# A change to a kernel

A Trainium2 kernel in raw Bass. Each change is traced through the code before it is run; then its result is given, and at the end why.

## The inputs

From the reference program:

~~~python
D_MODEL = 1024
BATCH = 1
SEQ = 1024
DEPTH = 1
GRID_W = 64
CTX_LEN = 256
D_MIX = D_MODEL
F_WIDTH = D_MIX // 4
N_FGROUPS = 4
FGROUP_DIM = F_WIDTH // N_FGROUPS
SSD_WIDTH = D_MIX - F_WIDTH
SSD_HEAD_DIM = 64
SSD_HEADS = SSD_WIDTH // SSD_HEAD_DIM
SSD_GROUPS = 4
HEADS_PER_GROUP = SSD_HEADS // SSD_GROUPS
D_STATE = 128
BC_WIDTH = SSD_GROUPS * D_STATE
CONV_DIM = SSD_WIDTH + 2 * BC_WIDTH
D_CONV = 7
CHUNK = 128
XBC_OFF = F_WIDTH + SSD_WIDTH
IN_WIDTH = XBC_OFF + CONV_DIM + 2 * SSD_HEADS
D_FF = -(-8 * D_MODEL // (3 * 256)) * 256
N_MOD = 6
EPS = 1e-6
DEPTH_2 = 2
N_MIXERS = 2
N_ATTN_LAYERS = (DEPTH_2 + 1) // 2
N_POOL_LAYERS = DEPTH_2 // 2
N_HEADS = 16
QK_NOPE_DIM = 64
QK_ROPE_DIM = 32
V_HEAD_DIM = 64
Q_LORA_RANK = 256
KV_LORA_RANK = 128
ROPE_THETA = 10000.0
Q_BLOCK = 128
POOL_WINDOWS = (2, 4, 8, 16)
N_POOL_GROUPS = 4
POOL_GROUP_DIM = D_MODEL // N_POOL_GROUPS
N_EXPERT_GROUPS = 8
EXPERTS_PER_GROUP = 8
TOP_K_IN_GROUP = 2
D_EXPERT = 256
LN_EPS = 1e-5
def setup_inputs(seed=0):
    out = dict(first_inputs(seed))
    for name, value in second_inputs(seed + 1).items():
        if name != "x":
            out[name + "_2"] = value
    return out
def setup_inputs(seed=0):
    import zlib
    import numpy as np
    out = dict(_drawn_inputs(seed))
    spreads = {}
    factors = {'ctx': 3.363,
     'b_ada': 2.746,
     'conv_b': 6.462,
     'd_skip': 7.714,
     'mla_q_norm_2': 8.0,
     'mla_kv_norm_2': 8.0,
     'pool_b_2': 3.255,
     'moe_b_grp_2': 21.82,
     'moe_b_exp_2': 24.087}
    for name, (base, spread) in spreads.items():
        noise = np.random.default_rng([zlib.crc32(name.encode()), seed]).standard_normal(out[name].shape)
        drawn = base * np.exp(spread * noise) if base else spread * noise
        out[name] = __import__('jax').numpy.asarray(drawn.astype(out[name].dtype))
    for name, factor in factors.items():
        out[name] = (out[name] * factor).astype(out[name].dtype)
    return out
~~~

## The kernel

This version passes the check below. Parts that the changes do not touch are left out, as marked.

~~~python
from contextlib import ExitStack
import numpy as np
import concourse.bass as bass
from concourse import mybir
F32 = mybir.dt.float32
F32R = mybir.dt.float32r
I32 = mybir.dt.int32
U32 = mybir.dt.uint32
BF16 = mybir.dt.bfloat16
ALU = mybir.AluOpType
ACT = mybir.ActivationFunctionType
AX = mybir.AxisListType
ds = bass.ds
P = 128
L = 1024
D = 1024
LC = 256
NT = L // P
NTC = LC // P
# ... lines 20 to 23 left out
HD = 64
NH = 12
NG = 4
HPG = NH // NG
# ... lines 28 to 49 left out
TURNS = (10, 11, 0, 12, 1, 13, 2, 14, 3, 4, 5, 6, 7, 8, 9, 15)
# ... lines 51 to 58 left out
C_ID, C_UP, C_LO, C_SUP, C_NEG, C_IOTA, C_TOK, C_CB, C_SB, C_FREQ = 0, 128, 256, 384, 512, 640, 768, 784, 912, 1040
# ... lines 60 to 67 left out
COL_GSSD, COL_QN, COL_KVN, COL_CB, COL_LN = 32, 38, 40, 41, 41 + NCV
# ... lines 69 to 111 left out
        back = i[None] - i[:, None]
# ... lines 113 to 120 left out
def modulation(nc, K, A):
    NTT = NT + NTC
    with ExitStack() as ctx:
        def sb(n, s, d=F32):
            return ctx.enter_context(nc.sbuf_tensor("ada_" + n, s, d))
# ... lines 126 to 133 left out
        mm, ev, tr, ok = K.sem("ada_mm"), K.sem("ada_ev"), K.sem("ada_tr"), K.sem("ada_ok")
# ... lines 135 to 140 left out
        with nc.Block() as block:
# ... lines 142 to 163 left out
            def _(pe):
# ... lines 165 to 178 left out
                last.then_inc(tr, 1)
# ... lines 180 to 193 left out
            def _(dve):
# ... lines 195 to 205 left out
                dve.wait_ge(tr, 1)
# ... lines 207 to 214 left out
def normed_to_feature_major(nc, K, tag, norm, jobs):
# ... lines 216 to 218 left out
    tr, ev_v, ev_a = K.sem(tag + "_tr"), K.sem(tag + "_ev_v"), K.sem(tag + "_ev_a")
    def bank(g):
        return K.ps[g % NBK]
    with nc.Block() as block:
        @block.scalar
        def _(act):
            for g, (k, t0, t, n, dst, A_, B_) in enumerate(groups):
                if g % 2 == 1:
                    act.wait_ge(tr, g + 1)
                    act.activation(dst[:, k, t * P:(t + n) * P], bank(g)[:, 0:n * P], ACT.Identity,
                                   scale=A_[:, k:k + 1], bias=B_[:, k:k + 1]).then_inc(ev_a, 1)
        @block.vector
        def _(dve):
            for g, (k, t0, t, n, dst, A_, B_) in enumerate(groups):
                if g % 2 == 0:
                    dve.wait_ge(tr, g + 1)
                    dve.tensor_scalar(dst[:, k, t * P:(t + n) * P], bank(g)[:, 0:n * P],
                                      A_[:, k:k + 1], B_[:, k:k + 1], ALU.mult, ALU.add).then_inc(ev_v, 1)
        @block.tensor
        def _(pe):
            for g, (k, t0, t, n, dst, A_, B_) in enumerate(groups):
                if g >= NBK:
                    pe.wait_ge(ev_v if g % 2 == 0 else ev_a, (g - NBK) // 2 + 1)
# ... lines 242 to 244 left out
                last.then_inc(tr, 1)
def projection_weights(K):
    flat = K.XF[:, :, :].rearrange("p a b -> p (a b)")
    K.wz = flat[:, 0:6 * L].rearrange("p (k n) -> p k n", k=KD)
    K.wu = flat[:, 6 * L:8 * L].rearrange("p (k n) -> p k n", k=KD)
    K.late = [flat[:, 10 * L:12 * L], flat[:, 12 * L:14 * L]]
    K.z_in, K.u_in, K.dt_in, K.g_in = (K.sem("pj_" + n) for n in ("z_in", "u_in", "dt_in", "g_in"))
# ... lines 252 to 258 left out
def projections(nc, K, A):
    w_dram = A["w_in"][0].rearrange("(k p) n -> p k n", p=P)
    XF, XFc, HT, HTc, ZT = K.XF, K.XFc, K.HT, K.HTc, K.ZT
    V = XF[:, 10:14, :].rearrange("p a b -> p (a b)").rearrange("p (t n) -> p t n", n=512)
    HH, HHc, HL, HLc = K.HH, K.HHc, K.HL, K.HLc
    ps = K.ps
# ... lines 265 to 267 left out
    with ExitStack() as ctx:
        def sb(n, s, d=F32):
            return ctx.enter_context(nc.sbuf_tensor("pj_" + n, s, d))
# ... lines 271 to 302 left out
        b_in, l_mm, l_ev, l_tr, l_br, l_bv = (K.sem("pj_l" + n) for n in ("bin", "mm", "ev", "tr", "br", "bv"))
        l_in = [K.sem(f"pj_lin{s}") for s in range(2)]
        modT, l_ok, one = sb("modT", [P, 16]), K.sem("pj_lok"), sb("one", [P, P])
        ident = K.cst[:, C_ID:C_ID + P]
        GATES = [(K.G1, 0, 1, 0, 6), (K.G1, 1, 1, 1, 7), (K.G2, 0, 2, 2, 6), (K.G2, 1, 2, 3, 7)]
        with nc.Block() as block:
            @block.sync
            def _(sp):
                def store_gate(n):
                    c, w = Z[n // NT]
                    sp.wait_ge(z_ev, n + 1)
                    sp.dma_start(K.zrow[:, n % NT, c:c + w], gate[n % 2][:, 0:w]).then_inc(z_out[n % 2], 16)
# ... lines 315 to 317 left out
                sp.dma_start(K.dskip[:, :], A["d_skip"].to_broadcast([P, NH])).then_inc(s_in, 16)
# ... lines 319 to 514 left out
            def _(pool):
                pool.memset(dT, 0.0).then_inc(dt_zero, 1)
                pool.memset(one[:, :], 1.0).then_inc(zero, 1)
# ... lines 518 to 523 left out
            def _(dve):
# ... lines 525 to 567 left out
                for n, (G, h, r, j, bank) in enumerate(GATES):
# ... lines 569 to 609 left out
def ssd(nc, K, A):
    XF, XFc, TOK, ps, cst = K.XF, K.XFc, K.TOK, K.ps, K.cst
    Y = XF[:, 0:6, :].rearrange("p a b -> p (a b)").rearrange("p (t n) -> p t n", n=SW)
    K.Y = Y
    ident = cst[:, C_ID:C_ID + P]
    xfc = XFc[:, :, :].rearrange("p a b -> p (a b)")
    NTT = NT + NTC
    fwd = [NT + c for c in range(NTC)] + list(range(NT))
    bwd = [NT + c for c in reversed(range(NTC))] + list(reversed(range(NT)))
    units = [(d, (fwd, bwd)[d][i]) for i in range(NTT) for d in range(2)]
    NU, NUC = len(units), 2 * NTC
    turns = [(NT + c, c) for c in range(NTC)] + [(t, t) for t in range(NTC, NT)] + [(t, t) for t in range(NTC)]
    def slot(t):
        return t - NT if t >= NT else t
    with ExitStack() as ctx:
        def sb(n, s, d=F32):
# ... lines 626 to 642 stand in the diff
            return a[:, t, d * NH:(d + 1) * NH].unsqueeze(2).to_broadcast([P, NH, n])
        def xi(u):
            return u - NUC
        K.v_back, K.z_back = K.sem("sd_vback"), K.sem("sd_zback")
        with nc.Block() as block:
# ... lines 648 to 654 stand in the diff
                    t, sl = turns[n]
                    if n >= 2:
                        pe.wait_ge(ev_a, n - 1)
                        pe.wait_ge(ev_v, n - 1)
                    for f in range(10):
                        last = pe.transpose(ps[3 * (n % 2) + f // 4][:, (f % 4) * P:(f % 4 + 1) * P], feat(t, f), ident)
# ... lines 661 to 679 stand in the diff
                    if u >= 1:
                        pe.wait_ge(st_v, u)
                    for g in range(NG):
                        last = pe.matmul(ps[6 + g // 2][:, (g % 2) * 192:(g % 2) * 192 + 192], TOK[:, slot(t), SW + g * P:SW + (g + 1) * P],
                                         XW[u % 2][:, :, :].rearrange("p h e -> p (h e)")[:, g * 192:(g + 1) * 192], start=True, stop=True)
                    last.then_inc(st_mm, 1)
                    if u < NUC:
                        return
                    pe.wait_ge(st_v, u - 1)
                    if xi(u) >= 1:
                        pe.wait_ge(yo_v, xi(u))
                    for g in range(NG):
                        last = pe.matmul(ps[4 + g // 2][:, (g % 2) * 192:(g % 2) * 192 + 192], feat(t, 10 + g),
                                         Hs[d][:, g * 192:(g + 1) * 192], start=True, stop=True)
                    last.then_inc(yo_mm, 1)
                    pe.wait_ge(m_ok, xi(u) + 1)
                    pe.wait_ge(xd_ok, xi(u) + 1)
# ... lines 697 to 703 stand in the diff
                pe.wait_ge(pre, 5)
                pe.wait_ge(one, 1)
# ... lines 706 to 711 stand in the diff
                    to_tokens(n)
                pe.wait_ge(ev_a, NTT)
                pe.wait_ge(ev_v, NTT)
                for u in range(NUC, NU + 1):
                    if u < NU:
                        stage_a(u)
                    if u > NUC:
                        stage_b(u - 1)
            @block.scalar
            def _(act):
                act.activation(W[:, 0, :], K.alog[:, :], ACT.Exp).then_inc(pre_a, 1)
                act.wait_ge(pre, 2)
                act.activation(ecs[:, :, :], dA[:, :, :], ACT.Exp)
                act.drain()
                act.activation(ecs[:, :, :], ecs[:, :, :], ACT.Ln, bias=1.0).then_inc(pre_a, 1)
                def to_tokens(n):
                    act.wait_ge(tr, n + 1)
                    for b in range(2):
                        last = act.activation(TOK[:, turns[n][1], b * 512:(b + 1) * 512], ps[3 * (n % 2) + b][:, :], ACT.Copy)
                    last.then_inc(ev_a, 1)
                for n in range(NT):
                    to_tokens(n)
                act.wait_ge(ready, 2)
                act.activation(ecs[:, :, :], cs[:, :, :], ACT.Exp)
                act.activation(W[:, :, :], W[:, :, :], ACT.Exp)
                act.activation(Eend[:, :, :], Eend[:, :, :], ACT.Exp).then_inc(pre_a, 1)
# ... lines 738 to 747 stand in the diff
                for d in range(2):
                    last = pool.memset(Hs[d][:, :], 0.0)
                pool.drain()
# ... lines 751 to 768 stand in the diff
                    h3 = Hs[d][:, :].rearrange("p (h e) -> p h e", e=HD)
                    pool.tensor_tensor(h3, h3, per_head(Eend, d, t, HD), ALU.mult).then_inc(dec, 1)
                    if u >= NUC:
                        pool.wait_ge(yo_v, xi(u) + 1)
                        pool.wait_ge(yd_v, xi(u) + 1)
                        pool.tensor_tensor(Y[:, t, :], Y[:, t, :], tmp[:, :], ALU.add).then_inc(y2, 1)
            @block.vector
            def _(dve):
                n24 = [P, NTT, 24]
                dve.tensor_tensor(dt[:, :, :], K.dtr[:, :, :], K.dtb[:, :].unsqueeze(1).to_broadcast(n24), ALU.add).then_inc(pre, 1)
                dve.wait_ge(pre, 1)
                dve.scalar_tensor_tensor(out=dA[:, :, :], in0=dt[:, :, :], scalar=-1.0, in1=dt[:, :, :],
                                         op0=ALU.mult, op1=ALU.min).then_inc(pre, 1)
                dve.wait_ge(pre, 2)
                dve.tensor_single_scalar(dt[:, :, :], dt[:, :, :], 0.0, ALU.max).then_inc(pre, 1)
                dve.wait_ge(pre_a, 2)
                dve.wait_ge(pre, 3)
                dve.tensor_tensor(dt[:, :, :], dt[:, :, :], ecs[:, :, :], ALU.add).then_inc(pre, 1)
                dve.wait_ge(pre, 4)
                dve.scalar_tensor_tensor(out=dA[:, :, :], in0=dt[:, :, :], scalar=-1.0,
                                         in1=W[:, 0, :].unsqueeze(1).to_broadcast(n24), op0=ALU.mult, op1=ALU.mult).then_inc(pre, 1)
                def to_tokens(n):
                    dve.wait_ge(tr, n + 1)
                    dve.tensor_copy(TOK[:, turns[n][1], 1024:1280], ps[3 * (n % 2) + 2][:, 0:256]).then_inc(ev_v, 1)
                for n in range(NT):
                    to_tokens(n)
                dve.wait_ge(csmm, 1)
# ... lines 796 to 817 stand in the diff
                    dve.wait_ge(dec, u + 1)
                    for b in range(2):
                        last = dve.tensor_tensor(Hs[d][:, b * 384:(b + 1) * 384], ps[6 + b][:, 0:384], Hs[d][:, b * 384:(b + 1) * 384], ALU.add)
                    last.then_inc(st_v, 1)
                def stage_b(u):
                    d, t = units[u]
# ... lines 824 to 830 stand in the diff
                        dve.wait_ge(y2, xi(u))
                    for b in range(2):
                        last = dve.tensor_tensor(tmp[:, b * 384:(b + 1) * 384].rearrange("p (h e) -> p h e", e=HD),
                                                 ps[4 + b][:, 0:384].rearrange("p (h e) -> p h e", e=HD),
                                                 ecs[:, t, d * NH + 6 * b:d * NH + 6 * b + 6].unsqueeze(2).to_broadcast([P, 6, HD]), ALU.mult)
                    last.then_inc(yo_v, 1)
                    state(u)
                    dve.wait_ge(yd_mm, xi(u) + 1)
                    for b in range(2):
                        last = dve.tensor_tensor(Y[:, t, b * 384:(b + 1) * 384], ps[2 + b][:, 0:384], Y[:, t, b * 384:(b + 1) * 384], ALU.add)
                    last.then_inc(yd_v, 1)
                for u in range(NUC):
# ... lines 843 to 845 left out
                dve.wait_ge(ev_a, NTT)
                for t in range(NT):
                    last = dve.tensor_tensor(Y[:, t, :].rearrange("p (h e) -> p h e", e=HD), TOK[:, t, 0:SW].rearrange("p (h e) -> p h e", e=HD),
                                             K.dskip[:, :].unsqueeze(2).to_broadcast([P, NH, HD]), ALU.mult)
                last.then_inc(ready, 1)
                for u in range(NUC, NU + 1):
                    if u < NU:
                        stage_a(u)
                    if u > NUC:
                        stage_b(u - 1)
def mixer_output(nc, K, A):
    Y, ZT, V, HT, X, ps = K.Y, K.ZT, K.V, K.HT, K.X, K.ps
# ... lines 858 to 860 left out
    with ExitStack() as ctx:
        def sb(n, s, d=F32):
            return ctx.enter_context(nc.sbuf_tensor("mo_" + n, s, d))
# ... lines 864 to 877 left out
        (wo_in, four, gat, sq, sqd, rt, inv, nrm, tr, eva, evv, f_ev, mm, cpy, sq2, var2, rt2, fin, addd) = (K.sem("mo_" + n) for n in (
            "woin", "four", "gat", "sq", "sqd", "rt", "inv", "nrm", "tr", "eva", "evv", "fev", "mm", "cpy", "sq2", "var2", "rt2", "fin", "addd"))
        dft_dram = A["dft"].rearrange("e (t p) c k -> (e t) p (c k)", p=P)
        K.x_out = [K.sem(f"mo_xout{t}") for t in range(NT)]
        with nc.Block() as block:
# ... lines 883 to 900 left out
            def _(pe):
# ... lines 902 to 910 left out
                for g in range(2 * NJ):
                    j, half = g // 2, g % 2
                    if g >= 4:
                        pe.wait_ge(eva if g % 2 == 0 else evv, (g - 4) // 2 + 1)
# ... lines 915 to 917 left out
                    last.then_inc(tr, 1)
                pe.wait_ge(f_ev, 4)
                pe.wait_ge(eva, NJ)
                pe.wait_ge(evv, NJ)
# ... lines 922 to 945 left out
            def _(act):
# ... lines 947 to 955 left out
                def split(n):
# ... lines 957 to 961 left out
                    if k >= 2:
                        act.wait_ge(eva if q == 0 else evv, k - 1)
# ... lines 964 to 975 left out
                for g in range(0, 2 * NJ, 2):
                    act.wait_ge(tr, g + 1)
                    act.activation(HT[:, 2 + g // 2, 0:512], ps[4 + g % 4][:, :], ACT.Identity,
                                   scale=K.cols[:, COL_GSSD + g // 2:COL_GSSD + g // 2 + 1], bias=0.0).then_inc(eva, 1)
# ... lines 980 to 1001 left out
            def _(dve):
                dve.wait_ge(K.z_back, 16)
                for t in range(NT):
                    dve.tensor_tensor(Y[:, t, :], Y[:, t, :], ZT[:, t, :], ALU.mult).then_inc(gat, 1)
# ... lines 1006 to 1012 left out
                def split(n):
# ... lines 1014 to 1018 left out
                    if q == 1 and k >= 2:
                        dve.wait_ge(evv, k - 1)
                    dve.tensor_tensor(w_lo[n % 4], wo[:, k, :], w_hi[n % 4].bitcast(F32), ALU.subtract)
                    dve.tensor_tensor(m_lo[n % 4], HT[:, k, q * 512:(q + 1) * 512], m_hi[n % 4].bitcast(F32), ALU.subtract).then_inc(s_lo, 1)
                for g in range(1, 2 * NJ, 2):
                    if g in (5, 7):
                        split((g - 5) // 2)
                    dve.wait_ge(tr, g + 1)
                    dve.tensor_scalar(HT[:, 2 + g // 2, 512:1024], ps[4 + g % 4][:, :],
                                      K.cols[:, COL_GSSD + g // 2:COL_GSSD + g // 2 + 1], None, ALU.mult).then_inc(evv, 1)
# ... lines 1029 to 1070 left out
def gate_up(nc, K, A, xreg, xreg_r):
    ps, X = K.ps, K.X
# ... lines 1073 to 1075 left out
    with ExitStack() as ctx:
        def sb(n, s, d=F32):
            return ctx.enter_context(nc.sbuf_tensor("gu_" + n, s, d))
# ... lines 1079 to 1107 left out
        K.gu_silud = silud
# ... lines 1109 to 1128 left out
        with nc.Block() as block:
# ... lines 1130 to 1156 left out
            def _(pe):
                keep_busy(pe, K, 7, 2)
                def turn(g):
# ... lines 1160 to 1165 left out
                    last.then_inc(tr, 1)
# ... lines 1167 to 1198 left out
            def _(act):
                act.wait_ge(var, 1)
                act.activation(rs[:, :], ss[:, :], ACT.Sqrt).then_inc(root, 1)
                def evict(g):
                    k, h = tile_group(g)
                    act.wait_ge(tr, g + 1)
                    act.activation(hi[g // 4][:, k % 4, :], turned_bank(g), ACT.Identity, scale=K.A2[:, k:k + 1],
                                   bias=K.B2[:, k:k + 1]).then_inc(b_hi, 1)
                    if g // 4 != 1:
                        act.activation(full_of(g), turned_bank(g), ACT.Identity, scale=K.A2[:, k:k + 1], bias=K.B2[:, k:k + 1]).then_inc(full, 1)
# ... lines 1209 to 1214 left out
                def split(u, i):
# ... lines 1216 to 1219 left out
                    elif u == 0 and i == 2:
                        act.wait_ge(tr, 16)
# ... lines 1222 to 1398 left out
    K.dn_raw = [xreg[:, 6 * D + s * D:6 * D + (s + 1) * D].rearrange("p (a n) -> p a n", n=512) for s in (2, 3, 0, 1)]
    K.dn_in = [K.sem(f"dn_r{s}") for s in range(NRAW)]
# ... lines 1401 to 1412 left out
    ps, X = K.ps, K.X
# ... lines 1414 to 1417 left out
        def sb(n, s, d=F32):
            return ctx.enter_context(nc.sbuf_tensor("dn_" + n, s, d))
        ops = [sb(f"op{s}", [P, 4, 512], F32R) for s in range(NSLOT)]
        raw = K.dn_raw
        K.dn_extra = extra = sb("extra", [P, NRAW, 512])
# ... lines 1423 to 1601 left out
def first_block(nc, K, A, lasting):
    K.midrow = nc.dram_tensor("midrow", [P, 7, NPAIR, 512], F32).ap()
    with ExitStack() as ctx, ExitStack() as x_ctx, ExitStack() as h_ctx:
        def right(stack, n, s, d=F32, line=32):
            return stack.enter_context(nc.sbuf_tensor(n, s, d, side="right", align_bytes=line))
        K.x_ss = right(ctx, "x_ss", [P, NT])
        K.G1, K.G2 = right(ctx, "G1", [P, D], line=LINE), right(ctx, "G2", [P, D])
# ... lines 1609 to 1611 left out
        K.HH = [h.rearrange("p (k n) -> p k n", k=KD) for h in half]
        K.HHc = high[:, KD * 512:KD * 512 + KD * LC].rearrange("p (k n) -> p k n", k=KD)
        xreg = right(x_ctx, "x1", [P, 10 * D])
        K.XC = xreg[:, :].rearrange("p (t n) -> p t n", n=D)
        K.X = K.XC[:, 0:NT, :]
        K.ZT = xreg[:, 0:NT * SW].rearrange("p (t n) -> p t n", n=SW)
        K.V = xreg[:, NT * SW:NT * SW + NT * 512].rearrange("p (t n) -> p t n", n=512)
        with ExitStack() as under:
            low = right(under, "h1r", [P, 10 * D], F32R)
        K.HL = low[:, 0:KD * L].rearrange("p (k t) -> p k t", t=L)
        K.HLc = low[:, KD * L:KD * L + KD * LC].rearrange("p (k t) -> p k t", t=LC)
        hreg = right(h_ctx, "h1", [P, 10 * D])
        K.HT = hreg[:, 0:KD * L].rearrange("p (k t) -> p k t", t=L)
        K.HTc = hreg[:, KD * L:KD * L + KD * LC].rearrange("p (k t) -> p k t", t=LC)
        K.TOK = hreg[:, :].rearrange("p (t n) -> p t n", n=SW + 512)
        K.hraw = hreg[:, :]
        with ExitStack() as ssd_ctx:
# ... lines 1629 to 1632 left out
            K.XF = ssd_ctx.enter_context(nc.sbuf_tensor("XF", [P, NCV, L], F32, align_bytes=LINE))
# ... lines 1634 to 1649 left out
        K.X = lasting.enter_context(nc.sbuf_tensor("x2", [P, NT, D], F32, align_bytes=LINE))[:, :, :]
# ... lines 1651 to 1657 left out
    K.wq_hi, K.wq_lo = ([[None, None] for s in range(2)] for n in range(2))
    K.wk_hi, K.wk_lo = [None, None], [None, None]
# ... lines 1660 to 1664 left out
        K.wk_hi[s], K.wk_lo[s] = place(2, 64), place(2, 64)
    K.CKV_hi, K.CKV_lo = place(1, L)[:, 0, :], place(1, L)[:, 0, :]
    K.CQ_hi = place(2, L)
# ... lines 1668 to 1690 left out
        last = pool.tensor_tensor(lo, x[:, :, :], hi.bitcast(F32), ALU.subtract)
    return last
def latents(nc, K, A):
    X, HT, ps, cst = K.X, K.HT, K.ps, K.cst
# ... lines 1695 to 1699 left out
        def sb(n, s, d=F32):
            return ctx.enter_context(nc.sbuf_tensor("la_" + n, s, d))
# ... lines 1702 to 1710 left out
        (w_in, p_in, pr, tr0, ev0, mm, ev, sq, var, rt, rc, nm, rope, sins, tr, eva, evv, vmm, ve, one) = (K.sem("la_" + n) for n in (
            "w_in", "p_in", "pr", "tr0", "ev0", "mm", "ev", "sq", "var", "rt", "rc", "nm", "rope", "sins", "tr", "eva", "evv", "vmm", "ve", "one"))
# ... lines 1713 to 1890 left out
    ps, cst = K.ps, K.cst
# ... lines 1892 to 1896 left out
        def sb(n, s, d=F32):
            return ctx.enter_context(nc.sbuf_tensor("at_" + n, s, d))
# ... lines 1899 to 1909 left out
        (m_ok, w_ok, item, q_ev, k_ev, mx, ex, tT, tv, ta, pv, rs_ok, rb_ok, rt, ov, rope) = (K.sem("at_" + n) for n in (
            "mask", "wok", "item", "qev", "kev", "mx", "ex", "tT", "tv", "ta", "pv", "rsok", "rbok", "rt", "ov", "rope"))
# ... lines 1912 to 2127 left out
    OF, X, ps, HT = K.HT, K.X, K.ps, K.VV
# ... lines 2129 to 2131 left out
        def sb(n, s, d=F32):
            return ctx.enter_context(nc.sbuf_tensor("ao_" + n, s, d))
# ... lines 2134 to 2279 left out
        def sb(n, s, d=F32):
            return ctx.enter_context(nc.sbuf_tensor("mla_" + n, s, d))
# ... lines 2282 to 2285 left out
        K.CQ = ctx.enter_context(nc.sbuf_tensor("mla_CQ", [P, 2, L], F32, align_bytes=LINE))
        K.CKV = sb("CKV", [P, L])
        K.KT = [[sb(f"KT{s}{w}", [P, L]) for w in range(2)] for s in range(2)]
        K.CS = [sb(f"CS{w}", [P, L]) for w in range(2)]
        K.VV = sb("VV", [P, NT, D])
        K.wo_in = K.sem("mla_wo_in", lasting=True)
        pairs = ExitStack()
        K.wq = [[pairs.enter_context(nc.sbuf_tensor(f"mla_wq{s}{w}", [P, 2, P], F32, side="right")) for w in range(2)] for s in range(2)]
        K.wk = [pairs.enter_context(nc.sbuf_tensor(f"mla_wk{s}", [P, 2, 64], F32, side="right")) for s in range(2)]
# ... lines 2295 to 2300 left out
        K.WO = sb("WO", [P, KD, D])
# ... lines 2302 to 2304 left out
        K.routing = R = routing_buffers(nc, K, "ro0_", (6, 7, 0), ((0, 4), (4, NT - 1), (NT - 1, NT)))
# ... lines 2306 to 2328 left out
    return (K.known_in[KNOWN.index(n)], 64) if n in KNOWN else (K.g_in[n % AHEAD], landed(n))
# ... lines 2330 to 2349 left out
    def sb(n, s, d=F32):
        return R.ctx.enter_context(nc.sbuf_tensor(tag + n, s, d, side="right"))
# ... lines 2352 to 2366 left out
    cst, NR, n, ts = K.cst, 8 + NE, b - a, slice(a, b)
# ... lines 2368 to 2406 left out
    pool.indirect_dma_start(place, None, K.xrow, bass.IndirectOffsetOnAxis(ap=K.GIDX[:, q:q + 1], axis=0),
                            bounds_check=L - 1, oob_is_err=False).then_inc(sem, 16)
def routing(nc, K, A, layer, tag, R):
    ps, cst = K.ps, K.cst
    xe, r_, Ak, AS = R.xe, R.r_, R.Ak, R.AS
    F, ovc = K.F, K.ovc
    with ExitStack() as ctx:
        def sb(n, s, d=F32):
            return ctx.enter_context(nc.sbuf_tensor(tag + n, s, d))
# ... lines 2416 to 2421 left out
        one, before, code, numbers = (sb(n, [P, P], BF16) for n in ("one", "before", "code", "numbers"))
# ... lines 2423 to 2561 left out
    ps, cst, F = K.ps, K.cst, K.F
    with ExitStack() as ctx:
        def sb(n, s, d=F32):
            return ctx.enter_context(nc.sbuf_tensor(tag + n, s, d))
# ... lines 2566 to 2646 left out
def ranked_experts(nc, K, A, layer, tag, ctx, E):
    ps, cst = K.ps, K.cst
    ident = cst[:, C_ID:C_ID + P]
    hr, place = K.hreg, K.place
    NW, NG, NY = len(TURNS), 4, 3
    passes = [WINDOW_PASSES[w] for w in TURNS]
    start = [FIRST_PASS[w] for w in TURNS]
    end = [a + n for a, n in zip(start, passes)]
# ... lines 2655 to 2664 left out
    def sb(n, s, d=F32):
        return ctx.enter_context(nc.sbuf_tensor(tag + n, s, d))
# ... lines 2667 to 2673 left out
    E.turned, E.multiplied, E.before_last, E.scattered = tx, ym, end[NW - 2], [(sc[i], 16 * len(range(i, MAIN, NY))) for i in range(NY)]
    E.x_read, E.windows = gd, NW
# ... lines 2676 to 2865 left out
    ps, cst = K.ps, K.cst
# ... lines 2867 to 2883 left out
        def wait(eng, sem, b, n, least=0):
# ... lines 2885 to 3049 left out
def moe(nc, K, A, layer, R, after):
    with ExitStack() as ctx:
        def sb(n, s, d=F32):
            return ctx.enter_context(nc.sbuf_tensor(f"moe{layer}_" + n, s, d, align_bytes=LINE))
        sb("room", [P, IN_RING, PIECE], F32)
        flat = K.weights[:, :, :].rearrange("p s n -> p (s n)")
        K.place = ring_places(K)
        K.g_in, K.known_in = [K.sem(f"moe{layer}_g{s}") for s in range(AHEAD)], K.known[layer]
        K.last_in = [K.sem(f"moe{layer}_last{k}") for k in range(2)]
        chosen = ExitStack()
        K.F = chosen.enter_context(nc.sbuf_tensor(f"moe{layer}_F", [P, 5, 2 * NT], F32))
        K.ovc = chosen.enter_context(nc.sbuf_tensor(f"moe{layer}_ovc", [NE, 1], F32))
# ... lines 3062 to 3064 left out
        K.WE = [w.rearrange("p (g n) -> p g n", n=PIECE) for w in raw]
        K.W13 = [w[:, 0:KD * 2 * DE].rearrange("p (k j n) -> p k j n", k=KD, j=2) for w in raw]
# ... lines 3067 to 3075 left out
        E = Memory()
# ... lines 3077 to 3101 left out
def between_experts(nc, K, A, R, ctx, E):
# ... lines 3103 to 3107 left out
    def sb(n, s, d=F32):
        return ctx.enter_context(nc.sbuf_tensor("be_" + n, s, d))
# ... lines 3110 to 3129 left out
    def sync(sp):
# ... lines 3131 to 3135 left out
        sp.wait_ge(E.x_read, E.windows)
        load_x(0)
        sp.wait_ge(E.multiplied, E.before_last)
# ... lines 3139 to 3142 left out
        sp.wait_ge(E.multiplied, MAIN)
# ... lines 3144 to 3175 left out
    def vector(dve):
# ... lines 3177 to 3185 left out
        def weights():
# ... lines 3187 to 3191 left out
            last.then_inc(ready, 1)
# ... lines 3193 to 3250 left out
    def scalar(act):
        def gate(t):
            act.wait_ge(y_in[t % NX], 16 * (t // NX + 1))
            act.activation(y[t % NX][:, 0, :], y[t % NX][:, 0, :], ACT.Identity, scale=K.GT[:, 0, t:t + 1], bias=0.0).then_inc(gated, 1)
        def first_root(t):
# ... lines 3256 to 3258 left out
            act.activation(d1[:, t:t + 1], q1[:, t:t + 1], ACT.Sqrt, scale=1.0 / D, bias=eps[:, 0:1]).then_inc(root1, 1)
        def first_norm(t):
# ... lines 3261 to 3264 left out
            act.activation(n_[t % NN], X[:, t, :], ACT.Identity, scale=d1[:, t:t + 1], bias=o1[:, t:t + 1]).then_inc(norm1, 1)
# ... lines 3266 to 3272 left out
        def second_root(t):
# ... lines 3274 to 3276 left out
            act.activation(d2[:, t, :], q2[:, t, :], ACT.Sqrt, scale=1.0 / D, bias=eps[:, 0:1]).then_inc(root2, 1)
        def second_norm(t):
            act.wait_ge(scale2, t + 1)
            act.activation(X[:, t, :], X[:, t, :], ACT.Identity, scale=d2[:, t, :], bias=o2[:, t, :]).then_inc(norm2, 1)
# ... lines 3281 to 3307 left out
    def tensor(pe):
# ... lines 3309 to 3323 left out
        def mix(t):
            if t == 0:
                pe.wait_ge(ready, 1)
# ... lines 3327 to 3363 left out
def final_norm(nc, K, A, ctx, E):
    X, ps = K.X, K.ps
    def sb(n, s, d=F32):
        return ctx.enter_context(nc.sbuf_tensor("fn_" + n, s, d))
# ... lines 3368 to 3377 left out
    gb_in, ones, gated, summed, root, scale, normed, out, stored, formed, added, taken = (K.sem("fn_" + n) for n in (
# ... lines 3379 to 3381 left out
    def sync(sp):
# ... lines 3383 to 3385 left out
        sp.wait_ge(E.x_read, E.windows)
        load_x(0)
        sp.wait_ge(E.multiplied, E.before_last)
        sp.dma_start(g, A["ln_g_2"][1, 1:2, :].to_broadcast([P, D])).then_inc(gb_in, 16)
        sp.dma_start(b, A["ln_b_2"][1, 1:2, :].to_broadcast([P, D])).then_inc(gb_in, 16)
        sp.wait_ge(E.multiplied, MAIN)
# ... lines 3392 to 3419 left out
    def vector(dve):
# ... lines 3421 to 3439 left out
        def scales(t):
# ... lines 3441 to 3443 left out
            dve.tensor_tensor(o1[:, t:t + 1], m1[:, t:t + 1], d1[:, t:t + 1], ALU.mult).then_inc(scale, 1)
# ... lines 3445 to 3453 left out
    def scalar(act):
        def gate(t):
# ... lines 3456 to 3460 left out
            act.activation(y[t][:, 0, :], y[t][:, 0, :], ACT.Identity, scale=K.GT[:, 0, t:t + 1], bias=0.0).then_inc(gated, 1)
# ... lines 3462 to 3464 left out
        act.wait_ge(E.turned, 2 * MAIN)
        for t in ON_PE:
            for k in range(2):
                act.activation(gates_on[:, t // 2, k, :], ident, ACT.Identity, scale=K.GT[:, k, t:t + 1], bias=0.0)
        act.activation(factor_on, ident, ACT.Copy, scale=ALPHA).then_inc(formed, 1)
        gate(0)
        for t in range(NT):
# ... lines 3472 to 3474 left out
            act.activation(junk, X[:, t, :], ACT.Square, bias=m1[:, t:t + 1], accum_out=q1[:, t:t + 1])
            act.drain()
            act.activation(d1[:, t:t + 1], q1[:, t:t + 1], ACT.Sqrt, scale=1.0 / D, bias=eps[:, 0:1]).then_inc(root, 1)
            if t == 0:
                gate(1)
            act.wait_ge(scale, t + 1)
            act.activation(X[:, t, :], X[:, t, :], ACT.Identity, scale=d1[:, t:t + 1], bias=o1[:, t:t + 1]).then_inc(normed, 1)
    return Programs(sync, gpsimd, tensor, scalar, vector)
def second_block(nc, K, A, lasting):
    K.yrow = nc.dram_tensor("yrow", [2 * L, D], F32).ap()
# ... lines 3485 to 3489 left out
    with ExitStack() as ctx:
        def sb(n, s, d=F32):
            return ctx.enter_context(nc.sbuf_tensor(n, s, d))
# ... lines 3493 to 3500 left out
        def mixer_and_norms(ctx, E):
            K.routing = routing_buffers(nc, K, "ro1_", (4, 5), ((0, 4), (4, NT)))
            return between_experts(nc, K, A, K.routing, ctx, E)
        def last_norm(ctx, E):
            return final_norm(nc, K, A, ctx, E)
# ... lines 3506 to 3512 left out
    def sem(name, lasting=False):
        s = nc.alloc_semaphore(name=name)
        if not lasting:
            held.append(s)
        return s
# ... lines 3518 to 3522 left out
def build(nc, A):
    with ExitStack() as ctx:
        def sb(n, s, d=F32):
            return ctx.enter_context(nc.sbuf_tensor(n, s, d))
        K = Memory()
        K.sem, K.clear = semaphore_pool(nc)
        K.psum = ctx.enter_context(nc.psum_tensor("psum", [P, 8, 512], F32))
        K.ps = [K.psum[:, i, :] for i in range(8)]
        K.cst = sb("cst", [P, C_W])
# ... lines 3532 to 3537 stand in the diff
_INS = ["x", "c", "ctx", "c_ctx", "w_ada", "b_ada", "g_pre_mix", "g_post_mix", "g_pre_ffn", "g_post_ffn", "w_in", "conv_w",
        "conv_b", "dt_bias", "a_log", "d_skip", "g_ssd", "w_out", "w_gate", "w_up", "w_down", "positions_2", "ln_g_2",
        "ln_b_2", "mla_w_in_2", "mla_q_norm_2", "mla_w_uq_2", "mla_kv_norm_2", "mla_w_ukv_2", "mla_w_o_2",
        "pool_w_2", "pool_b_2", "pool_scale_2", "moe_w_grp_2", "moe_b_grp_2", "moe_w_exp_2", "moe_b_exp_2",
        "moe_w1_2", "moe_w3_2", "moe_w2_2"]
_EXPERTS = ("moe_w1_2", "moe_w3_2", "moe_w2_2")
# ... lines 3544 to 3547 left out
def kernel(**inputs):
# ... lines 3549 to 3554 left out
    for name in [n for n in _INS if n not in _EXPERTS] + list(tables):
        a = np.ascontiguousarray(tables[name] if name in tables else inputs[name])
        arrays[f"in_{name}"] = a
        A[name] = nc.dram_tensor(f"in_{name}", a.shape, mybir.dt.from_np(a.dtype), kind="ExternalInput").ap()
    out = nc.dram_tensor("out_0", (1, L, D), F32, kind="ExternalOutput").ap()
# ... lines 3560 to 3563 left out
~~~

## The check

Each version is built for the chip and then run in the instruction-level simulator with its race detector on. The run must end, and the outputs must be finite and agree with the reference within bounds. A version can fail by a data race, a semaphore race, a deadlock, NaN or inf, wrong values, a read of memory that it has not written, or a refusal by the build. The simulator fills memory that was never written with NaN and refuses most reads of bytes that still belong to an earlier tile. The race detector takes semaphore waits and drains, with what follows from them, as order. Queue order serves between TensorE's matmuls and transposes, except in the row-tile case below; on another engine it does not order a compute instruction's write after an earlier compute instruction's read, whatever the distance. It also counts as data races, when nothing orders them, two engines on one PSUM bank and 32-partition quadrant, reads included; two matmuls from different row tiles of one tiling mode into one bank and quadrant; and two Pool instructions in which different Q7 cores both read or both write the same 16 partitions, the cores being counted from each operand's start partition. A wait on an engine's compute instruction covers its earlier compute instructions. Most reads of SBUF or PSUM bytes last written under another tensor's name are refused, padding included.

## Change 1, to the kernel above

~~~diff
--- before.py
+++ after.py
@@ -626,17 +626,20 @@
             return ctx.enter_context(nc.sbuf_tensor("sd_" + n, s, d))
         dt, dA, cs, ecs, W, Eend = (sb(n, [P, NTT, 24]) for n in ("dt", "dA", "cs", "ecs", "W", "Eend"))
         ones = sb("ones", [P, P])
-        E = [sb("E0", [P, NH, P]), xfc[:, 0:NH * P].rearrange("p (h q) -> p h q", q=P)]
+        E = [sb("E0", [P, NH, P])[:, :, :], xfc[:, 0:NH * P].rearrange("p (h q) -> p h q", q=P), sb("E2", [P, NH, P])[:, :, :]]
+        NE_ = len(E)
+        turned_sums = E[2][0:NH * NT, 0:2, :]
         SCM = [xfc[:, NH * P + 512 * i:NH * P + 512 * i + 512].rearrange("p (g q) -> p g q", q=P) for i in range(2)]
         M = sb("M", [P, NH, P])
         Hs = [sb(f"H{d}", [P, SW]) for d in range(2)]
         tmp = sb("tmp", [P, SW])
         XW = [sb(f"xw{i}", [P, NH, HD]) for i in range(2)]
-        XDT = sb("xdt", [P, NH, HD])
-        (tr, ev_a, ev_v, pre, pre_a, one, csmm, ready, hz, a_mm, a_v, e_ok, m_ok, xw_ok, xd_ok, st_mm, yo_mm, yd_mm,
-         st_v, yo_v, yd_v, dec, y0, y2) = (K.sem("sd_" + n) for n in (
-             "tr", "eva", "evv", "pre", "prea", "one", "csmm", "ready", "hz", "amm", "av", "eok", "mok", "xwok", "xdok",
-             "stmm", "yomm", "ydmm", "stv", "yov", "ydv", "dec", "y0", "y2"))
+        XDT = [sb(f"xdt{i}", [P, NH, HD]) for i in range(2)]
+        (tr, ev_a, ev_v, pre, pre_a, one, csmm, ready, a_mm, a_v, e_ok, m_ok, xw_ok, xd_ok, st_mm, yo_mm, yd_mm,
+         st_v, yo_v, yd_v, dec, y2, cs_ok, cs_out) = (K.sem("sd_" + n) for n in (
+             "tr", "eva", "evv", "pre", "prea", "one", "csmm", "ready", "amm", "av", "eok", "mok", "xwok", "xdok",
+             "stmm", "yomm", "ydmm", "stv", "yov", "ydv", "dec", "y2", "csok", "csout"))
+        e_in = [K.sem(f"sd_ein{i}") for i in range(NE_)]
         def feat(t, f):
             return XF[:, f, t * P:(t + 1) * P] if t < NT else XFc[:, f, (t - NT) * P:(t - NT + 1) * P]
         def per_head(a, d, t, n):
@@ -648,7 +651,20 @@
             @block.sync
             def _(sp):
                 sp.dma_start(K.V, K.vrow).then_inc(K.v_back, 16)
-                sp.dma_start(K.ZT, K.zrow).then_inc(K.z_back, 16)
+                sp.wait_ge(cs_ok, 1)
+                for d in range(2):
+                    sp.dma_start(K.csrow[d * NT:(d + 1) * NT, :].rearrange("t (h q) -> (t h) q", q=P), turned_sums[:, d, :]).then_inc(cs_out, 16)
+                sp.wait_ge(cs_out, 32)
+                sp.wait_ge(tr, NTC)
+                for u in range(NUC, NU):
+                    d, t = units[u]
+                    x = xi(u)
+                    if x >= NE_:
+                        sp.wait_ge(m_ok, x - NE_ + 1)
+                    sp.dma_start(E[x % NE_].rearrange("p h q -> p (h q)"),
+                                 K.csrow[d * NT + t:d * NT + t + 1, :].to_broadcast([P, NH * P])).then_inc(e_in[x % NE_], 16)
+                    if x == NE_ - 1:
+                        sp.dma_start(K.ZT, K.zrow).then_inc(K.z_back, 16)
             @block.tensor
             def _(pe):
                 def to_tokens(n):
@@ -661,19 +677,12 @@
                     last.then_inc(tr, 1)
                 def stage_a(u):
                     d, t = units[u]
-                    tri = cst[:, (C_UP, C_LO)[d]:(C_UP, C_LO)[d] + P]
-                    for b in range(4):
-                        n = 4 * xi(u) + b
-                        if n >= 2:
-                            pe.wait_ge(a_v, n - 1)
-                        if b == 0:
-                            for g in range(NG):
-                                last = pe.matmul(ps[n % 2][:, g * P:(g + 1) * P], feat(t, 6 + g), feat(t, 10 + g), start=True, stop=True)
-                        else:
-                            for j in range(4):
-                                h = d * NH + 4 * (b - 1) + j
-                                last = pe.matmul(ps[n % 2][:, j * P:(j + 1) * P], dA[:, t, h:h + 1].to_broadcast([P, P]), tri, start=True, stop=True)
-                        last.then_inc(a_mm, 1)
+                    n = xi(u)
+                    if n >= 2:
+                        pe.wait_ge(a_v, n - 1)
+                    for g in range(NG):
+                        last = pe.matmul(ps[n % 2][:, g * P:(g + 1) * P], feat(t, 6 + g), feat(t, 10 + g), start=True, stop=True)
+                    last.then_inc(a_mm, 1)
                 def stage_b(u):
                     d, t = units[u]
                     pe.wait_ge(xw_ok, u + 1)
@@ -697,7 +706,7 @@
                     if xi(u) >= 1:
                         pe.wait_ge(yd_v, xi(u))
                     for h in range(NH):
-                        last = pe.matmul(ps[2 + h // 6][:, (h % 6) * HD:(h % 6 + 1) * HD], M[:, h, :], XDT[:, h, :], start=True, stop=True)
+                        last = pe.matmul(ps[2 + h // 6][:, (h % 6) * HD:(h % 6 + 1) * HD], M[:, h, :], XDT[u % 2][:, h, :], start=True, stop=True)
                     last.then_inc(yd_mm, 1)
                 for n in range(NT):
                     to_tokens(n)
@@ -706,6 +715,10 @@
                 pe.matmul(ps[6][:, 0:120], cst[:, C_UP:C_UP + P], dA[:, :, 0:NH], start=True, stop=True)
                 pe.matmul(ps[6][:, 120:240], cst[:, C_LO:C_LO + P], dA[:, :, NH:24], start=True, stop=True)
                 pe.matmul(ps[6][:, 240:480], ones[:, :], dA[:, :, :], start=True, stop=True).then_inc(csmm, 1)
+                for d in range(2):
+                    tri = cst[:, (C_UP, C_LO)[d]:(C_UP, C_LO)[d] + P]
+                    last = pe.matmul(ps[7][0:NH * NT, d * P:(d + 1) * P], dA[:, 0:NT, d * NH:(d + 1) * NH], tri, start=True, stop=True)
+                last.then_inc(csmm, 1)
                 for u in range(NUC):
                     stage_b(u)
                 for n in range(NT, NTT):
@@ -738,10 +751,13 @@
                 for n in range(NT, NTT):
                     to_tokens(n)
                 for u in range(NUC, NU):
-                    act.wait_ge(a_v, 4 * xi(u) + 4)
-                    act.activation(E[u % 2][:, :, :], E[u % 2][:, :, :], ACT.Relu, scale=-1.0)
+                    d, t = units[u]
+                    x = xi(u)
+                    act.wait_ge(e_in[x % NE_], 16 * (x // NE_ + 1))
+                    for h in range(NH):
+                        act.activation(E[x % NE_][:, h, :], E[x % NE_][:, h, :], ACT.Relu, scale=-1.0, bias=cs[:, t, d * NH + h:d * NH + h + 1])
                     act.drain()
-                    act.activation(E[u % 2][:, :, :], E[u % 2][:, :, :], ACT.Exp, scale=-1.0).then_inc(e_ok, 1)
+                    act.activation(E[x % NE_], E[x % NE_], ACT.Exp, scale=-1.0).then_inc(e_ok, 1)
             @block.gpsimd
             def _(pool):
                 pool.memset(ones[:, :], 1.0).then_inc(one, 1)
@@ -751,18 +767,25 @@
                 pool.wait_ge(ready, 3)
                 pool.wait_ge(ev_a, NTC)
                 pool.wait_ge(ev_v, NTC)
-                for u, (d, t) in enumerate(units):
+                def weighted(u):
+                    d, t = units[u]
                     if u == NUC:
-                        pool.wait_ge(ready, 4)
                         pool.wait_ge(ev_a, NTT)
                     xs = TOK[:, slot(t), 0:SW].rearrange("p (h e) -> p h e", e=HD)
                     if u >= 2:
                         pool.wait_ge(st_mm, u - 1)
                     pool.tensor_tensor(XW[u % 2][:, :, :], xs, per_head(W, d, t, HD), ALU.mult).then_inc(xw_ok, 1)
                     if u >= NUC:
-                        if xi(u) >= 1:
-                            pool.wait_ge(yd_mm, xi(u))
-                        pool.tensor_tensor(XDT[:, :, :], xs, per_head(dt, d, t, HD), ALU.mult).then_inc(xd_ok, 1)
+                        if xi(u) >= 2:
+                            pool.wait_ge(yd_mm, xi(u) - 1)
+                        pool.tensor_tensor(XDT[u % 2][:, :, :], xs, per_head(dt, d, t, HD), ALU.mult).then_inc(xd_ok, 1)
+                weighted(0)
+                for u, (d, t) in enumerate(units):
+                    if u + 1 < NU:
+                        weighted(u + 1)
+                    if u == NUC:
+                        pool.wait_ge(ready, 4)
+                    if u >= NUC:
                         pool.wait_ge(yo_mm, xi(u) + 1)
                     if u >= 2:
                         pool.wait_ge(st_v, u - 1)
@@ -796,22 +819,18 @@
                 for d in range(2):
                     dve.tensor_copy(cs[:, :, d * NH:(d + 1) * NH], ps[6][:, d * 120:d * 120 + 120].rearrange("p (t h) -> p t h", h=NH))
                 dve.tensor_copy(Eend[:, :, :], ps[6][:, 240:480].rearrange("p (t h) -> p t h", h=24)).then_inc(ready, 1)
+                dve.wait_ge(csmm, 2)
+                dve.tensor_copy(turned_sums[:, :, :], ps[7][0:NH * NT, 0:2 * P].rearrange("p (d q) -> p d q", q=P)).then_inc(cs_ok, 1)
                 dve.drain()
                 dve.tensor_tensor(W[:, :, :], Eend[:, :, :], cs[:, :, :], ALU.subtract).then_inc(ready, 1)
                 dve.wait_ge(pre_a, 3)
                 dve.tensor_tensor(W[:, :, :], W[:, :, :], dt[:, :, :], ALU.mult).then_inc(ready, 1)
                 def stage_a(u):
                     d, t = units[u]
-                    for b in range(4):
-                        n = 4 * xi(u) + b
-                        dve.wait_ge(a_mm, n + 1)
-                        if b == 0:
-                            tri = cst[:, (C_UP, C_LO)[d]:(C_UP, C_LO)[d] + P].unsqueeze(1).to_broadcast([P, NG, P])
-                            dve.tensor_tensor(SCM[u % 2], ps[n % 2][:, :].rearrange("p (g q) -> p g q", q=P), tri, ALU.mult).then_inc(a_v, 1)
-                        else:
-                            h = 4 * (b - 1)
-                            dve.tensor_tensor(E[u % 2][:, h:h + 4, :], ps[n % 2][:, :].rearrange("p (g q) -> p g q", q=P),
-                                              cs[:, t, d * NH + h:d * NH + h + 4].unsqueeze(2).to_broadcast([P, 4, P]), ALU.subtract).then_inc(a_v, 1)
+                    n = xi(u)
+                    dve.wait_ge(a_mm, n + 1)
+                    tri = cst[:, (C_UP, C_LO)[d]:(C_UP, C_LO)[d] + P].unsqueeze(1).to_broadcast([P, NG, P])
+                    dve.tensor_tensor(SCM[u % 2], ps[n % 2][:, :].rearrange("p (g q) -> p g q", q=P), tri, ALU.mult).then_inc(a_v, 1)
                 def state(u):
                     d, t = units[u]
                     dve.wait_ge(st_mm, u + 1)
@@ -824,7 +843,7 @@
                     dve.wait_ge(e_ok, xi(u) + 1)
                     if xi(u) >= 1:
                         dve.wait_ge(yd_mm, xi(u))
-                    dve.tensor_tensor(M[:, :, :].rearrange("p (g r) q -> p g r q", r=HPG), E[u % 2][:, :, :].rearrange("p (g r) q -> p g r q", r=HPG),
+                    dve.tensor_tensor(M[:, :, :].rearrange("p (g r) q -> p g r q", r=HPG), E[xi(u) % NE_].rearrange("p (g r) q -> p g r q", r=HPG),
                                       SCM[u % 2].unsqueeze(2).to_broadcast([P, NG, HPG, P]), ALU.mult).then_inc(m_ok, 1)
                     dve.wait_ge(yo_mm, xi(u) + 1)
                     if xi(u) >= 1:
@@ -3532,6 +3551,7 @@
         K.cols = sb("cols", [P, NCOL])
         K.A1, K.B1, K.A2, K.B2 = (sb(n, [P, KD]) for n in ("A1", "B1", "A2", "B2"))
         K.xrow = nc.dram_tensor("xrow", [L, D], F32).ap()
+        K.csrow = nc.dram_tensor("csrow", [2 * NT, NH * P], F32).ap()
         K.zrow, K.vrow = nc.dram_tensor("zrow", [P, NT, SW], F32).ap(), nc.dram_tensor("vrow", [P, NT, 512], F32).ap()
         first_block(nc, K, A, ctx)
         second_block(nc, K, A, ctx)
~~~

### Trace

1. The diff, hunk by hunk.
- Buffers: `E` becomes three APs (E0, `xfc[0:1536]`, new E2). `turned_sums` is `E[2][0:96, 0:2, :]`. `XDT` is doubled. Semaphores hz and y0 go; cs_ok, cs_out and three e_in arrive.
- SP: stores turned_sums to `K.csrow`, then loads broadcast rows into E. The ZT load moves to x == 2.
- PE: stage_a shrinks to one bank per unit. A new matmul pair writes ps[7]. XDT is indexed by u % 2.
- ACT: waits on e_in, runs 12 Relu with bias cs, then Exp.
- Pool: `weighted(u + 1)` runs one unit ahead, and `ready` 4 is waited later.
- DVE: copies ps[7], stage_a writes only SCM, and M reads `E[xi(u) % NE_]`.
- Build: csrow is [16, 1536] in DRAM.

2. Removed names. Are hz or y0 still used? The printed ssd body has neither. The unprinted lines 843 to 845 follow `for u in range(NUC):`. Three lines is what state(u) plus the DVE loop for the last two to_tokens needs, since PE waits `ev_v, NTT`. No printed line keeps either name.

3. Column sums. `pe.matmul(ps[7][0:96, d*P:(d+1)*P], dA[:, 0:NT, d*NH:(d+1)*NH], tri)` has a stationary operand of 8 x 12 = 96 columns in (t, h) order, K = 128, N = 128. Row t*12+h holds sum over p of dA[p,t,h]*tri[p,q]. The removed broadcast matmul put that same row on every partition. The output starts at partition 0 and stays in one bank. The second `start=True` clears bits only, and nothing accumulates. The operand is a partition dim and two element steps, a form the Trainium skill allows. dA is complete by `pe.wait_ge(pre, 5)`.

4. Bank 7. to_tokens uses banks 0 to 5. DVE reads ps[7] after csmm 2, and reads ps[6] after csmm 1 while PE may write ps[7], which is another bank. The next write of ps[7] is stage_b(0), which waits xw_ok 1. Pool gives that after `ready` 3, and DVE raises that after the ps[7] copy and a drain. Closed.

5. Store and reload. DVE writes 96 partitions of E2 and raises cs_ok. SP waits 1 and issues two stores. `"t (h q) -> (t h) q"` merges since 12*128 = 1536, giving [96, 128] on both sides. The full `cs_out` 32 comes before any load, so DRAM read-after-write holds. It also covers overwriting E2 at x = 2. The row read is d*8 + t, at most 15.

6. Is E[1] still context data when loaded? It covers XFc columns 0 to 1535, features 0 to 5. The readers are the transposes of turns 0 and 1, and `sp.wait_ge(tr, NTC)` waits 2. Later units with t >= NT return before feat(t, 10+g). SCM ends at column 1536 + 1024 = 2560 as before.

7. The E ring. NUC = 4, NU = 20, so x = 0..15. x = 3 waits m_ok 1, meaning M(0) has read E[0]. x = 8 waits m_ok 6, meaning x = 5 is consumed. x = 15 waits 13, meaning x = 12. ACT waits e_in[x%3] for 16, 16, 16, 32, ..., and x = 15 waits 96 on slot 0. Can two loads in flight share a semaphore? Load x+3 follows m_ok(x), which follows e_ok(x), which follows the full count of load x. No.

8. ACT arithmetic. Relu(-E + cs[p]) is relu(cs[p] - cs[q]), formerly Relu(-(cs[q] - cs[p])). Exp with scale -1 is unchanged, and a drain separates the two. cs was written before `ready` 2, which ACT waited. The bias is a legal [P, 1] fp32 pointer. Per-head slices are disjoint.

9. stage_a. PE writes bank xi%2 and for n >= 2 waits a_v n-1, so SCM(n-2) has been formed. n = 15 waits 14. DVE waits a_mm n+1. Does DVE overwrite SCM[0] at u = 6 after M(4) has only been issued? stage_b(4) waits yd_mm 1, and that matmul waited m_ok 1. Later trips repeat this. Banks 0 and 1 were last read by to_tokens, covered by the ev_a and ev_v waits of 10.

10. Pool run-ahead. At loop u = 3, `weighted(4)` waits ev_a 10 before dec 4 is raised. Can that hang? PE stage_b(3) needs xw_ok 4 (already given at loop 2) and st_v 3, and state(2) needs dec 3 (given). PE then transposes turns 8 and 9, waiting only ev_a and ev_v 7 and 8. ACT evicts both without state(3). The wait clears. The overwritten TOK slots 0 and 1 were read by weighted(0..3), covered by xw_ok 4 before those transposes.

11. Steady loop. At u = 10, x = 6: weighted(11) waits st_mm 10 and yd_mm 6, both from stage_b(9). That stage needs xw_ok 10, xd_ok 6 and m_ok 6, with dec 10 already raised at loop 9. No cycle. XDT[1] was last read by u = 9, xi 5, whose yd_mm count is 6: the wait matches. At u = 5, xi is 1 and XDT[1] is unused. At u = 19 no weighted call is made. Moving `ready` 4 is harmless, since Y is first touched by Pool after it. The early reads take TOK columns 0 to 767, which DVE also only reads.

12. ZT. It lands in xreg columns 0 to 6143, V above them. Its reader waits `K.z_back` 16 in mixer_output. At x = 2 the load is issued once. Closed.

13. Space. Growth is 6144 + 3072 = 9216 bytes. ssd's own is 5760 + 512 + 2*6144 (E) + 6144 (M) + 6144 (H) + 3072 + 6144 + 6144 = 46208. XF is 57344, x1 and h1 81920, G1 and G2 8192, cst 4976, small tensors about 2450. The sum is near 201100 without XFc. XFc's allocation is left out: with 14 features it adds 14336 and would pass about 208 KiB by over 2 KiB, with 10 it adds 10240 and leaves under 2 KiB. The total cannot be fixed from the printed lines.

14. Weighing. Every new wait count, ring index and bank closes. The riskiest new access is the broadcast load into E[x % 3]: it is closed by `sp.wait_ge(m_ok, x - NE_ + 1)` and, for its first trips, by cs_out 32 and tr 2. What remains is SBUF space through XFc's unseen shape, and the builder's acceptance of a two-step stationary operand. The forecast is a pass.

Verdict before the run: it passes the check (chance of passing: 79 in 100).

### Result

The version was refused by the build.

~~~text
AssertionError: matmul: the stationary operand (lhsT) lowers to [[240, 128], [24, 8], [1, 12]], which must be a [K, M] pattern with exactly one free dimension (got 3 dims including the partition dim); slice or rearrange lhsT so its free dims merge (the compiler back end: "RHS AP can only have one free dimension")
  line 3556, in build: first_block(nc, K, A, ctx)
  line 1665, in first_block: ssd(nc, K, A)
  line 668, in ssd: @block.tensor
  line 720, in _: last = pe.matmul(ps[7][0:NH * NT, d * P:(d + 1) * P], dA[:, 0:NT, d * NH:(d + 1) * NH], tri, start=True, stop=True)
~~~

## Trying a fix

The message refuses `lhsT` of line 720. `dA` is [P, NTT, 24] with NTT = 10, so a partition row has 240 elements. `dA[:, 0:NT, d * NH:(d + 1) * NH]` takes 12 of every 24 columns for 8 tiles: [[240, 128], [24, 8], [1, 12]]. Since 24 is not 12 * 1, the two free dimensions cannot merge, while a stationary operand may have only one. The change set this off by making `dA` stationary; the kept `dA` slices on `ps[6]` are moving operands. Step 3 accepted the two element steps, and step 14 only named them as a risk. The repair can supply 96 adjacent columns per direction in (t, h) order. A DVE copy does that; separate matmuls per tile would put outputs at partitions 12t. `E[2][:, 2:4, 0:96]` is free before the x = 2 load. The other printed stationary operands in `ssd` have one free dimension.

~~~diff
--- before.py
+++ after.py
@@ -630,4 +630,5 @@
         NE_ = len(E)
         turned_sums = E[2][0:NH * NT, 0:2, :]
+        packed = E[2][:, 2:4, 0:NH * NT]
         SCM = [xfc[:, NH * P + 512 * i:NH * P + 512 * i + 512].rearrange("p (g q) -> p g q", q=P) for i in range(2)]
         M = sb("M", [P, NH, P])
@@ -711,5 +712,5 @@
                 for n in range(NT):
                     to_tokens(n)
-                pe.wait_ge(pre, 5)
+                pe.wait_ge(pre, 6)
                 pe.wait_ge(one, 1)
                 pe.matmul(ps[6][:, 0:120], cst[:, C_UP:C_UP + P], dA[:, :, 0:NH], start=True, stop=True)
@@ -718,5 +719,5 @@
                 for d in range(2):
                     tri = cst[:, (C_UP, C_LO)[d]:(C_UP, C_LO)[d] + P]
-                    last = pe.matmul(ps[7][0:NH * NT, d * P:(d + 1) * P], dA[:, 0:NT, d * NH:(d + 1) * NH], tri, start=True, stop=True)
+                    last = pe.matmul(ps[7][0:NH * NT, d * P:(d + 1) * P], packed[:, d, :], tri, start=True, stop=True)
                 last.then_inc(csmm, 1)
                 for u in range(NUC):
@@ -811,4 +812,8 @@
                 dve.scalar_tensor_tensor(out=dA[:, :, :], in0=dt[:, :, :], scalar=-1.0,
                                          in1=W[:, 0, :].unsqueeze(1).to_broadcast(n24), op0=ALU.mult, op1=ALU.mult).then_inc(pre, 1)
+                dve.wait_ge(pre, 5)
+                for d in range(2):
+                    last = dve.tensor_copy(packed[:, d, :].rearrange("p (t h) -> p t h", h=NH), dA[:, 0:NT, d * NH:(d + 1) * NH])
+                last.then_inc(pre, 1)
                 def to_tokens(n):
                     dve.wait_ge(tr, n + 1)
~~~

The operand becomes one run of 96 columns. DVE waits `pre` 5 before the copies and PE waits `pre` 6 before reading them. The load into `E[2]` follows `cs_out` 32, hence `cs_ok` and `csmm` 2, so both matmuls have finished reading. `turned_sums` uses other bytes, and no space is added. The space total left open in step 13, and later builder refusals that this one hid, remain the main risk. Chance of passing: 82 in 100.

The patched version failed with a data race.

~~~text
RaceCondition: Single-core race (core 0)
READ(XFc) without proper synchronization with prior op WRITE(XFc) which is DVE instruction #306, but this READ is only synchronized with DVE instructions through #297.
Prior Instruction I-3338 : DVE TensorTensor wait:S[sd_amm]>=1 out=[dt.float32@XFc_set+1536:[[2560, 128], [1, 512]]] in=[dt.float32@psum_set:[[4096, 128], [1, 512]], dt.float32@cst_set+128:[[1244, 128], [0, 4], [1, 128]]] op=AluOpType.mult  update:S[sd_av]++1
Current Instruction I-3342 : DVE TensorTensor wait:S[sd_eok]>=1 out=[dt.float32@sd_M_set:[[1536, 128], [1, 1536]]] in=[dt.float32@sd_E0_set:[[1536, 128], [1, 1536]], dt.float32@XFc_set+1536:[[2560, 128], [128, 4], [0, 3], [1, 128]]] op=AluOpType.mult  update:S[sd_mok]++1
~~~

### A second try, on top of the first

The run shows the first cause was right and its fault gone: the build passes, and a race that it hid now shows. The write, I-3338, is `stage_a`'s product into `SCM[0]`, XFc column 1536, updating `sd_av`. The read, I-3342, is `stage_b`'s product into `M`, reading `E0` and that `SCM[0]` after `sd_eok` 1. Both run on DVE, whose queue order does not order them. The read is synchronized only through DVE #297, the write being #306. Before the change ACT waited `a_v, 4 * xi(u) + 4` before raising `e_ok`, so `e_ok` implied SCM. The change replaced that wait by `e_in`, so `e_ok` now covers only E. Step 9 checked SCM's overwriting, not this read. The repair must supply SCM's completion at its reader: `a_v` reaches `xi(u) + 1` with unit u's product. A wait in DVE's `stage_b` does so for every unit, without delaying ACT.

~~~diff
--- before.py
+++ after.py
@@ -847,4 +847,5 @@
                     d, t = units[u]
                     dve.wait_ge(e_ok, xi(u) + 1)
+                    dve.wait_ge(a_v, xi(u) + 1)
                     if xi(u) >= 1:
                         dve.wait_ge(yd_mm, xi(u))
~~~

`stage_a(u)` stands before `stage_b(u)` in DVE's queue and raises `a_v` to `xi(u) + 1`, so the wait always clears. The next unit's increment comes from the same engine after the counted one. `SCM` overwriting stays ordered through `yd_mm`, which follows `m_ok`. E's reuse follows `m_ok`, and the first read of Y follows `ready` 4 through `dec`. A further race later in the kernel remains possible but seems less likely. Chance of passing: 85 in 100.

The patched version passed the check.

The first run got past the builder and the second passed. The first try's "by making `dA` stationary" is not exact: the removed matmuls already had `dA[:, t, h:h+1].to_broadcast([P, P])` as their stationary operand, and what the change brought is the slice over several tiles and heads. The patch cures both faults for the check; the patched version was not run on a chip. `pe.wait_ge(pre, 6)` also holds back the three `ps[6]` matmuls, which need only `pre` 5, so their overlap with the packing copies is given up. The `a_v` wait is needed only at x = 0: for x >= 1 `dve.wait_ge(yd_mm, xi(u))` already covers the `SCM` write.

## Why change 1 failed

The deciding rule comes from the build's message: a stationary operand must have exactly one free dimension. Before the change each stationary slice of `dA` was a single column, broadcast, so the row step never counted.

The second fault falls under the check's order rule: waits and drains order a read after a write on DVE, and queue order does not. Before the change, ACT's wait on `a_v` carried that order to DVE through `e_ok`.

On a chip. The build refuses this version, so no program exists and nothing reaches a chip.

The trace in hindsight. Step 3 went wrong: "The operand is a partition dim and two element steps, a form the Trainium skill allows." The SBUF page describes operand patterns in general, which does not settle what `lhsT` may be. Step 14 named "a two-step stationary operand" as a remaining risk but still forecast a pass. The slice width 12 against row step 24 was printed.

Step 9 checked only the overwrite of SCM. At x = 0 DVE reads SCM with no wait that covers its own write: neither e_ok 1 nor a_mm 2 follows from a_v 1. For x >= 1 the wait `yd_mm, xi(u)` still covers it, since PE waited m_ok x, and M(x - 1) stands after the SCM(x) write in the DVE program. The first try's run reported this race, and the patched version, which adds a wait on `a_v`, passed.

The VectorE page says that a same-engine read-after-write is not made safe by the engine's own pipeline flush, though one intervening instruction, as stage_a's next one is here, removed the stale reads it measured. Step 14's "Every new wait count, ring index and bank closes" missed this fault too.

To carry over. When a matmul's stationary operand becomes a slice of a multi-dim tensor, check that its free dims merge into one (outer step = inner count times inner step). When a wait leaves another engine's path, list every same-engine read that it also ordered.
